# A change to a kernel

A Trainium2 kernel in raw Bass for eight cores. Each change is traced through the code before it is run; then its result is given, and at the end why.

## The inputs

From the reference program:

~~~python
D_MODEL = 1024
BATCH = 8
SEQ = 2048
DEPTH = 1
DEC_BATCH = 128
DEC_SEQ = 8
PAST_LEN = 16384
PAGE_SIZE = 128
MIX_WIDTH = D_MODEL
CONV_DIM = MIX_WIDTH // 2
CONV_GROUPS = 8
CONV_K = 3
HEADS_B = 8
HEAD_DIM_B = (MIX_WIDTH - CONV_DIM) // HEADS_B
CHUNK_DIM = HEADS_B * HEAD_DIM_B
CHUNK = 128
D_FF = ((8 * D_MODEL // 3 + 127) // 128) * 128
PLE_DIM = 256
IN_COLS = 3 * CONV_DIM + 2 * CHUNK_DIM
EPS = 1e-6
kernel_name = "hymba_conv_gmlp_macaron_step"
def setup_inputs(seed: int = 0) -> dict:
    key = jax.random.key(seed)
    ks = iter(jax.random.split(key, 40))
    f32 = jnp.float32
    def nrm(shape, scale):
        return jax.random.normal(next(ks), shape, f32) * scale
    def gain(shape):
        return 1.0 + 0.05 * jax.random.normal(next(ks), shape, f32)
    d = {}
    d["x_prompt"] = nrm((BATCH, SEQ, D_MODEL), 1.0)
    d["x_sample"] = nrm((DEC_BATCH, DEC_SEQ, D_MODEL), 1.0)
    d["p_prompt"] = nrm((DEPTH, BATCH, SEQ, PLE_DIM), 1.0)
    d["p_sample"] = nrm((DEPTH, DEC_BATCH, DEC_SEQ, PLE_DIM), 1.0)
    d["state_conv"] = nrm((DEPTH, DEC_BATCH, CONV_K - 1, CONV_DIM), 1.0)
    d["ffn1_pre_g"] = gain((DEPTH, D_MODEL))
    d["ffn1_post_g"] = gain((DEPTH, D_MODEL))
    d["ffn1_w_gate"] = nrm((DEPTH, D_MODEL, D_FF), D_MODEL ** -0.5)
    d["ffn1_w_up"] = nrm((DEPTH, D_MODEL, D_FF), D_MODEL ** -0.5)
    d["ffn1_w_down"] = nrm((DEPTH, D_FF, D_MODEL), D_FF ** -0.5)
    d["mix_pre_g"] = gain((DEPTH, D_MODEL))
    d["mix_post_g"] = gain((DEPTH, D_MODEL))
    d["w_in"] = nrm((DEPTH, D_MODEL, IN_COLS), D_MODEL ** -0.5)
    d["conv_w"] = nrm((DEPTH, CONV_K, CONV_DIM), CONV_K ** -0.5)
    d["v_norm_g"] = gain((DEPTH, HEADS_B, HEAD_DIM_B))
    d["w_s"] = nrm((DEPTH, HEADS_B, CHUNK, CHUNK), CHUNK ** -0.5)
    d["b_s"] = 1.0 + nrm((DEPTH, HEADS_B, CHUNK), 0.1)
    d["out_g_a"] = gain((DEPTH, CONV_DIM))
    d["out_g_b"] = gain((DEPTH, CHUNK_DIM))
    d["w_out"] = nrm((DEPTH, MIX_WIDTH, D_MODEL), MIX_WIDTH ** -0.5)
    d["ffn2_pre_g"] = gain((DEPTH, D_MODEL))
    d["ffn2_post_g"] = gain((DEPTH, D_MODEL))
    d["ffn2_w_gate"] = nrm((DEPTH, D_MODEL, D_FF), D_MODEL ** -0.5)
    d["ffn2_w_up"] = nrm((DEPTH, D_MODEL, D_FF), D_MODEL ** -0.5)
    d["ffn2_w_down"] = nrm((DEPTH, D_FF, D_MODEL), D_FF ** -0.5)
    d["ple_w_gate"] = nrm((DEPTH, D_MODEL, D_MODEL), D_MODEL ** -0.5)
    d["ple_w_proj"] = nrm((DEPTH, PLE_DIM, D_MODEL), PLE_DIM ** -0.5)
    d["ple_post_g"] = gain((DEPTH, D_MODEL))
    return d
~~~

## The kernel

This version passes the check below.

~~~python
import numpy as np
import concourse.bass as bass
import concourse.mybir as mybir
from concourse.bass_utils import run_bass_kernel_spmd
F32 = mybir.dt.float32
BF16 = mybir.dt.bfloat16
AF = mybir.ActivationFunctionType
ALU = mybir.AluOpType
AX = mybir.AxisListType
NCORES = 8
D = 1024
FF = 2816
NFF = 22
SEQ = 2048
NSAMP = 128
NTOK = SEQ + NSAMP
WMAX = 1152
PLE = 256
EPS = 1e-6
NSLOT = 8
SLOT_EL = 4096
NFILL = 44
BIGF = 13824
G1POST, GMPRE, GMPOST, G2PRE, G2POST, GPLE = range(6)
NGAIN = 6
CW, CGV, CGA, CGB, CG1 = 0, 12, 16, 20, 24
NGC = 32
_COLLECT = None
_USED = None
class Ev:
    __slots__ = ("sem", "val", "key", "idx")
    def __init__(self, sem, val, key, idx=None):
        self.sem, self.val, self.key, self.idx = sem, val, key, idx
def _flat(evs, out):
    for e in evs:
        if e is None:
            continue
        if isinstance(e, (list, tuple)):
            _flat(e, out)
        else:
            out.append(e)
    return out
class Eng:
    def __init__(self, nc, e, name):
        self.e, self.name = e, name
        self.sem = nc.alloc_semaphore("sem_" + name)
        self.n = 0
        self.idx = 0
        self.seen = {}
    def wait(self, *evs):
        best = {}
        for ev in _flat(evs, []):
            if ev.key not in best or best[ev.key].val < ev.val:
                best[ev.key] = ev
        for ev in best.values():
            if self.seen.get(ev.key, 0) >= ev.val:
                continue
            self.e.wait_ge(ev.sem, ev.val)
            self.seen[ev.key] = ev.val
            if _COLLECT is not None and ev.idx is not None:
                _COLLECT.add((ev.key, ev.idx))
    def mark(self, ins):
        self.idx += 1
        if _USED is not None and (self.name, self.idx) not in _USED:
            return Ev(self.sem, self.n, self.name, self.idx)
        self.n += 1
        ins.then_inc(self.sem, 1)
        return Ev(self.sem, self.n, self.name, self.idx)
class DmaSem:
    def __init__(self, nc, name):
        self.sem = nc.alloc_semaphore(name)
        self.name = name
        self.n = 0
    def add(self, ins):
        self.n += 16
        ins.then_inc(self.sem, 16)
        return Ev(self.sem, self.n, self.name)
class Bank:
    def __init__(self, ap):
        self.t = ap
        self.free = []
class Pass:
    def __init__(self, idx, rows, tiles, sample):
        self.idx, self.rows, self.tiles, self.sample = idx, rows, tiles, sample
        self.nb = len(rows)
    def blocks(self, ti):
        c0, w = self.tiles[ti]
        return list(range(c0 // 128, (c0 + w) // 128))
PASSES = [
    Pass(0, [128 * b for b in range(8)] + [SEQ], [(0, 384), (384, 384), (768, 384)], 8),
    Pass(1, [1024 + 128 * b for b in range(8)], [(0, 512), (512, 512)], None),
]
def build_program():
    nc = bass.Bass("TRN2", target_bir_lowering=False)
    def din(name, shape):
        return nc.dram_tensor(name, list(shape), F32, kind="ExternalInput").ap()
    def dout(name, shape):
        return nc.dram_tensor(name, list(shape), F32, kind="ExternalOutput").ap()
    x_d = din("x", [NTOK, D])
    xT_d = din("xT", [128, 8 * NTOK])
    pT_d = din("pT", [128, 2, NTOK])
    sc_d = din("sc", [128, 4, 32])
    gain_d = din("gain", [NGAIN, D])
    gcol_d = din("gcol", [128, NGC])
    gv_d = din("gv", [1, 512])
    w_d = din("w", [NFILL, 128, SLOT_EL])
    wsT_d = din("wsT", [128, 8, 128])
    wsS_d = din("wsS", [128, 8, 8])
    bs_d = din("bs", [2, 4, 128])
    y_d = dout("y", [NTOK, D])
    ncp_d = dout("ncp", [128, 8])
    ncs_d = dout("ncs", [128, 128])
    cvp_d = dout("cvp", [128, 512])
    cvs_d = dout("cvs", [128, 512])
    SP = Eng(nc, nc.sync, "sp")
    PE = Eng(nc, nc.tensor, "pe")
    ACT = Eng(nc, nc.scalar, "act")
    DVE = Eng(nc, nc.vector, "dve")
    POOL = Eng(nc, nc.gpsimd, "pool")
    h_t = nc.alloc_sbuf_tensor("h", [128, 9, D], F32)
    nT_t = nc.alloc_sbuf_tensor("nT", [128, 8, WMAX], BF16)
    big_t = nc.alloc_sbuf_tensor("big", [128, 2 * BIGF], BF16)
    ring_t = nc.alloc_sbuf_tensor("ring", [128, NSLOT, SLOT_EL], BF16)
    gain_t = nc.alloc_sbuf_tensor("gains", [128, 3, D], F32)
    zsc_t = nc.alloc_sbuf_tensor("zsc", [128, 2, D], F32)
    sg_t = nc.alloc_sbuf_tensor("sg", [128, 2, 512], F32)
    nbr_t = nc.alloc_sbuf_tensor("nbr", [128, 2, 8, 128], BF16)
    ones_t = nc.alloc_sbuf_tensor("ones", [128, 128], BF16)
    wmT_t = nc.alloc_sbuf_tensor("wmT", [128, 8, 128], BF16)
    wmTs_t = nc.alloc_sbuf_tensor("wmTs", [128, 8, 128], BF16)
    bbc_t = nc.alloc_sbuf_tensor("bbc", [128, 4, 128], F32)
    gc_t = nc.alloc_sbuf_tensor("gc", [128, NGC], F32)
    st_t = nc.alloc_sbuf_tensor("st", [128, 16, 4], F32)
    sv_t = nc.alloc_sbuf_tensor("sv", [128, 4, 3, 8], F32)
    carry_t = nc.alloc_sbuf_tensor("carry", [128, 4, 2], F32)
    sct_t = nc.alloc_sbuf_tensor("sct", [128, 4, 32], F32)
    ncv_t = sct_t
    bigf = big_t[:].bitcast(F32)
    hmid = big_t[:, 0:NFF * WMAX].rearrange("p (j s) -> p j s", j=NFF)
    ZR, YAB, MIXO = 0, 4608, 9216
    pT_v = bigf[:, 12672:12672 + 1152].bitcast(BF16).rearrange("p (k s) -> p k s", k=2)
    def nb(b, j0):
        return hmid[:, j0:j0 + 8, b * 128:(b + 1) * 128]
    def gb(b):
        i = b % 6
        return zsc_t[:, i - 4, :] if i >= 4 else bigf[:, 1024 * i:1024 * (i + 1)]
    ps = [nc.alloc_psum_tensor("ps%d" % i, [128, 1024], F32) for i in range(4)]
    banks = [Bank(ps[i // 2][:, 512 * (i % 2):512 * (i % 2) + 512]) for i in range(8)]
    rot = {"all": 0, "pair": 0, "tp": 0}
    def get_bank():
        b = banks[rot["all"] % 8]
        rot["all"] += 1
        assert b.free is not None
        PE.wait(b.free)
        b.free = None
        return b
    def get_tp():
        b = banks[6 + rot["tp"] % 2]
        rot["tp"] += 1
        assert b.free is not None
        PE.wait(b.free)
        b.free = None
        return b
    def get_pair():
        i = rot["pair"] % 3
        rot["pair"] += 1
        lo, hi = banks[2 * i], banks[2 * i + 1]
        assert lo.free is not None and hi.free is not None
        PE.wait(lo.free, hi.free)
        lo.free = hi.free = None
        return ps[i], lo, hi
    def mm_group(out_ap, pairs, wait=None, kwait=None):
        PE.wait(wait)
        n = len(pairs)
        ins = None
        for i, (l, r) in enumerate(pairs):
            if kwait is not None:
                PE.wait(kwait[i])
            ins = nc.tensor.matmul(out_ap, l, r, start=(i == 0), stop=(i == n - 1))
        return PE.mark(ins)
    def act(wait, **kw):
        ACT.wait(wait)
        return ACT.mark(nc.scalar.activation(**kw))
    def stt(wait, out, in0, scalar, in1, op0=ALU.mult, op1=ALU.mult):
        DVE.wait(wait)
        return DVE.mark(nc.vector.scalar_tensor_tensor(out=out, in0=in0, scalar=scalar, in1=in1, op0=op0, op1=op1))
    def tt(wait, out, in0, in1, op):
        DVE.wait(wait)
        return DVE.mark(nc.vector.tensor_tensor(out=out, in0=in0, in1=in1, op=op))
    def copy_v(wait, out, in_):
        DVE.wait(wait)
        return DVE.mark(nc.vector.tensor_copy(out, in_))
    slot_sem = [[DmaSem(nc, "slot%d_%d" % (i, hf)) for hf in range(2)] for i in range(NSLOT)]
    slot_rel = [None] * NSLOT
    fill_ev = {}
    wr = {"issued": 0, "used": 0, "limit": 2 * NFILL, "owed": 0}
    MAXFLY = 3
    FULL, HALF = SLOT_EL, SLOT_EL // 2
    FILL_W = [FULL] * 16 + [HALF] + [FULL] * 5 + [FULL] * 2 + [FULL] * 16 + [HALF] + [FULL] * 2 + [HALF]
    assert len(FILL_W) == NFILL
    def issue_next():
        f = wr["issued"]
        if f >= 2 * NFILL:
            return
        if f >= wr["limit"]:
            wr["owed"] += 1
            return
        s = f % NSLOT
        POOL.wait(slot_rel[s], fill_ev.get(f - MAXFLY))
        ev = []
        for o in range(0, FILL_W[f % NFILL], HALF):
            ev.append(slot_sem[s][o // HALF].add(
                nc.gpsimd.dma_start(out=ring_t[:, s, o:o + HALF], in_=w_d[f % NFILL, :, o:o + HALF])))
        fill_ev[f] = ev
        wr["issued"] += 1
    def hold_fills(n=0):
        wr["limit"] = wr["issued"] + n
    def pay_owed(wait, limit=2 * NFILL):
        POOL.wait(wait)
        wr["limit"] = limit
        n, wr["owed"] = wr["owed"], 0
        for _ in range(n):
            issue_next()
    def release(f, ev):
        slot_rel[f % NSLOT] = ev
        issue_next()
    def next_fill():
        f = wr["used"]
        wr["used"] += 1
        return f, fill_ev[f]
    def slot(f, kw, n):
        return ring_t[:, f % NSLOT, 0:kw * n].rearrange("p (k n) -> p k n", k=kw)
    gain_sem = [DmaSem(nc, "gain%d" % i) for i in range(3)]
    gain_ev = {}
    def gain_load(i, wait=None):
        if i >= 2 * NGAIN:
            return
        SP.wait(wait)
        gain_ev[i] = gain_sem[i % 3].add(nc.sync.dma_start(
            out=gain_t[:, i % 3, :], in_=gain_d[i % NGAIN:i % NGAIN + 1, :].broadcast_to([128, D])))
    def gain(i):
        return gain_t[:, i % 3, :]
    st_n = {"i": 0}
    def rstd_of(src, junk, wait, n, c=1.0):
        e = st_n["i"] % 16
        st_n["i"] += 1
        s = st_t[:, e, :]
        e1 = act(wait, out=junk, in_=src, func=AF.Square, accum_out=s[:, 0:1])
        e2 = act([e1], out=s[:, 1:2], in_=s[:, 0:1], func=AF.Ln, bias=c * EPS, scale=c / n)
        e3 = act([e2], out=s[:, 2:3], in_=s[:, 1:2], func=AF.Exp, scale=-0.5)
        return s[:, 2:3], e3
    nT_ev = {}
    t_sem = [DmaSem(nc, "t%d" % i) for i in range(2)]
    t_ev = [None, None]
    t_n = {"i": 0}
    def turn_buffer():
        i = t_n["i"] % 2
        return nbr_t[:, i, :, :], t_ev[i]
    def turn(b, src, wait):
        i = t_n["i"] % 2
        t_n["i"] += 1
        SP.wait(wait, t_ev[1 - i])
        nT_ev[b] = t_ev[i] = t_sem[i].add(
            nc.sync.dma_start(out=nT_t[:, :, b * 128:(b + 1) * 128], in_=src, transpose=True))
    h_ev = {}
    def pre(b, gi, dst, junk_wait=None):
        r, e3 = rstd_of(h_t[:, b, :], dst, [h_ev[b], junk_wait], D)
        e = stt([e3, gain_ev[gi]], dst, h_t[:, b, :].rearrange("p (k s) -> p k s", k=8), r,
                gain(gi).rearrange("p (k s) -> p k s", k=8))
        return e
    pc = {"ev": None}
    def pchain(ins):
        pc["ev"] = POOL.mark(ins)
        POOL.wait(pc["ev"])
        return pc["ev"]
    CB = 10368
    wst_v = bigf[:, CB:CB + 1024].rearrange("p (h s) -> p h s", h=8)
    wss_v = bigf[:, CB + 1024:CB + 1088].rearrange("p (h s) -> p h s", h=8)
    mask_v = bigf[:, CB + 1088:CB + 1216]
    mbd_v = bigf[:, CB + 1216:CB + 1344]
    h_sem = [DmaSem(nc, "h%d" % b) for b in range(9)]
    xt_sem = [DmaSem(nc, "xt%d" % i) for i in range(3)]
    hflat = h_t[:].rearrange("p b d -> p (b d)")
    XT = {(0, ti): hflat[:, 8 * c0:8 * (c0 + w)] for ti, (c0, w) in enumerate(PASSES[0].tiles)}
    XT[1, 0] = bigf[:, 8192:12288]
    XT[1, 1] = bigf[:, 4096:8192]
    xt_ev = {}
    def xt_load(P, ti, wait=None):
        c0, w = P.tiles[ti]
        SP.wait(wait)
        o = 8 * (c0 if P.idx == 0 else WMAX + c0)
        xt_ev[P.idx, ti] = xt_sem[ti].add(nc.sync.dma_start(out=XT[P.idx, ti], in_=xT_d[:, o:o + 8 * w]))
    def x_load(P, b, wait=None):
        SP.wait(wait)
        h_ev[b] = h_sem[b].add(nc.sync.dma_start(out=h_t[:, b, :], in_=x_d[P.rows[b]:P.rows[b] + 128, :]))
    c_sem = DmaSem(nc, "consts")
    gc_sem = DmaSem(nc, "gcol")
    xt_load(PASSES[0], 0)
    ev_gc = gc_sem.add(nc.sync.dma_start(out=gc_t[:], in_=gcol_d))
    ev_ones = pchain(nc.gpsimd.memset(ones_t[:], 1.0 / 512.0))
    pchain(nc.gpsimd.memset(mask_v, 1.0))
    pchain(nc.gpsimd.affine_select(out=mask_v, in_=mask_v, compare_op=ALU.is_ge, fill=0.0, base=0,
                                   pattern=[[1, 128]], channel_multiplier=-1))
    mbd3 = mbd_v.rearrange("p (q s) -> p q s", q=16)
    pchain(nc.gpsimd.memset(mbd_v, 1.0))
    pchain(nc.gpsimd.affine_select(out=mbd3, in_=mbd3, compare_op=ALU.is_ge, fill=0.0, base=0,
                                   pattern=[[-8, 16], [0, 8]], channel_multiplier=1))
    pchain(nc.gpsimd.affine_select(out=mbd3, in_=mbd3, compare_op=ALU.is_ge, fill=0.0, base=7,
                                   pattern=[[8, 16], [0, 8]], channel_multiplier=-1))
    pchain(nc.gpsimd.affine_select(out=mbd_v, in_=mbd_v, compare_op=ALU.is_ge, fill=0.0, base=0,
                                   pattern=[[1, 128]], channel_multiplier=-1))
    ev_pc = pchain(nc.gpsimd.memset(carry_t[:], 0.0))
    while wr["issued"] < NSLOT:
        issue_next()
    for ti in range(1, 3):
        xt_load(PASSES[0], ti, [fill_ev[ti - 1][0]])
    act([ev_ones], out=st_t[:, 0, 0:1], in_=ones_t[:, 0:1], func=AF.Ln)
    warm = banks[7]
    PE.wait(ev_ones)
    for _ in range(90):
        ins = nc.tensor.matmul(warm.t[:, 0:128], ones_t[:], ones_t[:], start=True, stop=True)
    warm.free = PE.mark(ins)
    const = {}
    def const_loads():
        c_sem.add(nc.sync.dma_start(out=wst_v, in_=wsT_d))
        c_sem.add(nc.sync.dma_start(out=wss_v, in_=wsS_d))
        c_sem.add(nc.sync.dma_start(out=sct_t[:], in_=sc_d))
        for hf in range(2):
            const["ev"] = c_sem.add(nc.sync.dma_start(out=bbc_t[64 * hf:64 * hf + 64, :, :],
                                                      in_=bs_d[hf:hf + 1, :, :].broadcast_to([64, 4, 128])))
    def late_consts():
        const["wm"] = tt([ev_pc, const["ev"]], wmT_t[:], wst_v, mask_v.unsqueeze(1).broadcast_to([128, 8, 128]),
                         ALU.mult)
        const["wms"] = tt([ev_pc, const["ev"]], wmTs_t[:].rearrange("p h (q t) -> p h q t", q=16),
                          wss_v.unsqueeze(2).broadcast_to([128, 8, 16, 8]),
                          mbd3.unsqueeze(1).broadcast_to([128, 8, 16, 8]), ALU.mult)
    def gcol(i):
        return gc_t[:, i:i + 1]
    sg_free = [None, None]
    sgc = {"i": 0}
    hm = {"ev": None}
    def gu_unit(P, f, fev, j0, ti, guard, hook=None):
        c0, w = P.tiles[ti]
        cols = slice(c0, c0 + w)
        evl = None
        for jj in range(2):
            j = j0 + jj
            sv = ring_t[:, f % NSLOT, 2048 * jj:2048 * jj + 2048]
            wg = sv[:, 0:1024].rearrange("p (k n) -> p k n", k=8)
            wu = sv[:, 1024:2048].rearrange("p (k n) -> p k n", k=8)
            kw = xn_ev.get((P.idx, ti))
            bg = get_bank()
            evg = mm_group(bg.t[:, 0:w], [(wg[:, k, :], nT_t[:, k, cols]) for k in range(8)],
                           wait=[fev[jj], [nT_ev[b] for b in P.blocks(ti)] if kw is None else None], kwait=kw)
            bu = get_bank()
            evl = mm_group(bu.t[:, 0:w], [(wu[:, k, :], nT_t[:, k, cols]) for k in range(8)])
            si = sgc["i"] % 2
            sgc["i"] += 1
            ev_s = act([evg, sg_free[si]], out=sg_t[:, si, 0:w], in_=bg.t[:, 0:w], func=AF.Silu)
            bg.free = ev_s
            hm["ev"] = tt([ev_s, evl, guard(j)], hmid[:, j, cols], bu.t[:, 0:w], sg_t[:, si, 0:w], ALU.mult)
            bu.free = hm["ev"]
            sg_free[si] = hm["ev"]
            if hook is not None and jj == hook[0]:
                hook[1]()
        return evl
    def gu_stage(P, heads, guard, hooks=None, order=None):
        hooks = hooks or {}
        hd = [next_fill() for _ in range(heads)]
        evl = None
        nt = len(P.tiles)
        for s, ti in order or [(s, ti) for ti in range(nt) for s in range(heads)]:
            f, fev = hd[s]
            evl = gu_unit(P, f, fev, 2 * s, ti, guard, hooks.get((s, ti)))
            if ti == nt - 1:
                release(f, evl)
        for s in range(heads, NFF // 2):
            f, fev = next_fill()
            for ti in range(nt):
                evl = gu_unit(P, f, fev, 2 * s, ti, guard, hooks.get((s, ti)))
            release(f, evl)
    xn_ev = {}
    def x_square(P, ti, wait=None):
        c0, w = P.tiles[ti]
        X = XT[P.idx, ti].rearrange("p (k s) -> p k s", k=8)
        sq = []
        for i in range(0, 8, 2):
            o = nT_t[:, i:i + 2, c0:c0 + w]
            if (P.idx, ti) == (0, 0) and i % 4:
                sq.append(tt([xt_ev[P.idx, ti]], o, X[:, i:i + 2, :], X[:, i:i + 2, :], ALU.mult))
            else:
                sq.append(act([xt_ev[P.idx, ti], wait], out=o, in_=X[:, i:i + 2, :], func=AF.Square))
        return sq
    def x_stat(P, ti, sq, bank_of):
        c0, w = P.tiles[ti]
        bank = bank_of()
        PE.wait(ev_ones)
        ins = None
        for k in range(8):
            PE.wait(sq[k // 2])
            ins = nc.tensor.matmul(bank.t[:, 0:w], ones_t[:], nT_t[:, k, c0:c0 + w], start=(k == 0), stop=(k == 7))
        ev = PE.mark(ins)
        e1 = act([ev], out=bank.t[:, 0:w], in_=bank.t[:, 0:w], func=AF.Ln, bias=EPS, scale=0.5)
        return bank, act([e1], out=bank.t[:, 0:w], in_=bank.t[:, 0:w], func=AF.Exp, scale=-0.5)
    def x_apply(P, ti, bank, e2):
        c0, w = P.tiles[ti]
        X = XT[P.idx, ti].rearrange("p (k s) -> p k s", k=8)
        out = []
        for k in range(8):
            out.append(stt([e2, ev_gc], nT_t[:, k, c0:c0 + w], X[:, k, :], gcol(CG1 + k), bank.t[:, 0:w]))
        bank.free = out[-1]
        xn_ev[P.idx, ti] = out
        return out[-1]
    zfree = [None, None]
    def post_stat(b, pair, ev, c, j0):
        pt, lo, hi = pair
        return rstd_of(pt[:].rearrange("p (k s) -> p k s", k=8), nb(b, j0), [ev], D, c)
    def post_apply(b, pair, st, gi):
        pt, lo, hi = pair
        zi = b % 2
        r, e3 = st
        DVE.wait(h_ev[b])
        e = stt([e3, gain_ev[gi], zfree[zi]], zsc_t[:, zi, :], pt[:], r, gain(gi))
        lo.free = hi.free = e
        h_ev[b] = zfree[zi] = tt([e], h_t[:, b, :], h_t[:, b, :], zsc_t[:, zi, :], ALU.add)
        return e
    def proj_block(P, b, nk, lhs, per, fl, wait, release_as_used):
        pair = get_pair()
        pt, lo, hi = pair
        PE.wait(wait)
        ins = None
        if release_as_used:
            for k in range(nk):
                f, fev = fl[k // per]
                PE.wait(fev)
                sv = slot(f, per, 1024) if (k // per) * per + per <= nk else slot(f, nk - (k // per) * per, 1024)
                for o, half in ((lo, 0), (hi, 1)):
                    ins = nc.tensor.matmul(o.t, lhs(k), sv[:, k % per, half * 512:half * 512 + 512],
                                           start=(k == 0), stop=(k == nk - 1))
                if k % per == per - 1 or k == nk - 1:
                    ev = PE.mark(ins)
                    release(f, ev)
            return pair, ev
        for o, half in ((lo, 0), (hi, 1)):
            for k in range(nk):
                f, fev = fl[k // per]
                PE.wait(fev)
                sv = ring_t[:, f % NSLOT, (k % per) * 1024 + half * 512:(k % per) * 1024 + half * 512 + 512]
                ins = nc.tensor.matmul(o.t, lhs(k), sv, start=(k == 0), stop=(k == nk - 1))
        return pair, PE.mark(ins)
    def tok_stage(P, nk, nfl, lhs, wait, gpost, c, lag, j0, pre_fn, hooks=None):
        fl = [next_fill() for _ in range(nfl)]
        pend = None
        for b in range(P.nb):
            last = b == P.nb - 1
            pair, ev = proj_block(P, b, nk, lambda k, b=b: lhs(b, k), 4, fl, wait(b), last)
            if hooks and b in hooks:
                hooks[b]()
            st = post_stat(b, pair, ev, c, j0)
            e = post_apply(b, pair, st, gpost)
            if lag == 1:
                pre_fn(b, ev)
            else:
                if pend is not None:
                    pre_fn(*pend)
                pend = (b, ev)
        if pend is not None:
            pre_fn(*pend)
        return e
    vo_sem = DmaSem(nc, "vo")
    gv_sem = DmaSem(nc, "gv")
    o_sem = DmaSem(nc, "small")
    cnt = {"sq": 0, "v": 0, "vn": 0}
    carry = {"ev": ev_pc}
    def mixer(P):
        nt = len(P.tiles)
        wm = max(w for _, w in P.tiles)
        zt = [bigf[:, ZR + i * 4 * (wm + 2):ZR + (i + 1) * 4 * (wm + 2)].rearrange("p (c s) -> p c s", c=4)
              for i in range(2)]
        zs = bigf[:, ZR + 3088:ZR + 3728].rearrange("p (c q s) -> p c q s", c=4, q=16)
        yab = bigf[:, YAB:YAB + 4 * WMAX].rearrange("p (c s) -> p c s", c=4)
        mixo = bigf[:, MIXO:MIXO + 4 * WMAX].rearrange("p (c s) -> p c s", c=4)
        vn = [bigf[:, ZR + 256 * i:ZR + 256 * (i + 1)].bitcast(BF16) for i in range(8)]
        sq = [bigf[:, ZR + 2048 + 256 * i:ZR + 2304 + 256 * i].bitcast(BF16) for i in range(4)]
        gvb = bigf[:, ZR + 3072:ZR + 3584]
        vout = bigf[:, ZR + 3584:ZR + 4096]
        sqv = [sg_t[:, i, :] for i in range(2)]
        fC, evC = next_fill()
        fH, evH = next_fill()
        def proj(f, fev, ti, c):
            c0, w = P.tiles[ti]
            b = get_bank()
            sv = slot(f, 8, 512)
            ev = mm_group(b.t[:, 0:w], [(sv[:, k, c * 128:(c + 1) * 128], nT_t[:, k, c0:c0 + w]) for k in range(8)],
                          wait=[fev, [nT_ev[x] for x in P.blocks(ti)]])
            return b, ev
        def parts(ti):
            c0, w = P.tiles[ti]
            smp = P.sample is not None and P.sample in P.blocks(ti)
            return c0, w, (w - 128 if smp else w), smp
        conv_ev = {}
        ev_zi = None
        e_carry = carry["ev"]
        evl = None
        for ti in range(nt):
            c0, w, wp, smp = parts(ti)
            z = zt[ti % 2]
            if ti == 0:
                ev_zi = copy_v([e_carry, ev_pc], z[:, :, 0:2], carry_t[:])
            if smp:
                ev_zs = copy_v([const["ev"]], zs[:, :, :, 0:2], sct_t[:].rearrange("p c (q s) -> p c q s", q=16))
            ca = []
            for c in range(4):
                b, evl = proj(fC, evC, ti, c)
                e = act([evl, conv_ev.get(ti - 2)], out=z[:, c, 2:2 + wp], in_=b.t[:, 0:wp], func=AF.Copy)
                if smp:
                    e = act(None, out=zs[:, c, :, 2:10], in_=b.t[:, wp:w].rearrange("p (q s) -> p q s", q=16),
                            func=AF.Copy)
                b.free = e
                ca.append(e)
            if ti == nt - 1:
                release(fC, evl)
            zev = []
            for c in range(4):
                b, evl = proj(fH, evH, ti, c)
                e = tt([evl, ca[c]], z[:, c, 2:2 + wp], b.t[:, 0:wp], z[:, c, 2:2 + wp], ALU.mult)
                if smp:
                    zv = zs[:, c, :, 2:10]
                    e = tt(None, zv, b.t[:, wp:w].rearrange("p (q s) -> p q s", q=16), zv, ALU.mult)
                b.free = e
                zev.append(e)
            if ti == nt - 1:
                release(fH, evl)
            if ti + 1 < nt:
                ev_zi2 = copy_v([zev[3], conv_ev.get(ti - 1)], zt[(ti + 1) % 2][:, :, 0:2], z[:, :, wp:wp + 2])
            else:
                e_carry = copy_v([zev[3]], carry_t[:], z[:, :, wp:wp + 2])
            ce = []
            for c in range(4):
                e = act([zev[c], ev_zi], out=yab[:, c, c0:c0 + wp], in_=z[:, c, 2:2 + wp], func=AF.Copy,
                        scale=gcol(CW + 8 + c))
                if smp:
                    e = act(None, out=yab[:, c, c0 + wp:c0 + w].rearrange("p (q s) -> p q s", q=16),
                            in_=zs[:, c, :, 2:10], func=AF.Copy, scale=gcol(CW + 8 + c))
                ce.append(e)
            for sh, kk in ((1, 1), (2, 0)):
                for c in range(4):
                    o = yab[:, c, c0:c0 + wp]
                    e = stt([ce[c], ev_zi], o, z[:, c, 2 - sh:2 - sh + wp], gcol(CW + kk * 4 + c), o,
                            ALU.mult, ALU.add)
                    if smp:
                        o = yab[:, c, c0 + wp:c0 + w].rearrange("p (q s) -> p q s", q=16)
                        e = stt([ev_zs], o, zs[:, c, :, 2 - sh:10 - sh], gcol(CW + kk * 4 + c), o, ALU.mult, ALU.add)
                    ce[c] = e
            conv_ev[ti] = ce
            if smp:
                e_ncv = copy_v([zev, ev_zs], ncv_t[:].rearrange("p c (q s) -> p c q s", q=16), zs[:, :, :, 8:10])
                SP.wait(e_ncv)
                o_sem.add(nc.sync.dma_start(out=ncs_d, in_=ncv_t[:].rearrange("p c s -> p (c s)")))
            if ti + 1 < nt:
                ev_zi = ev_zi2
        carry["ev"] = e_carry
        conv_all = [conv_ev[nt - 1], e_carry]
        if P.sample is not None:
            conv_all.append(e_ncv)
        if P.idx == 1:
            SP.wait(e_carry)
            o_sem.add(nc.sync.dma_start(out=ncp_d, in_=carry_t[:].rearrange("p c s -> p (c s)")))
        SP.wait(conv_all)
        ev_gv = gv_sem.add(nc.sync.dma_start(out=gvb, in_=gv_d.broadcast_to([128, 512])))
        fV, evV = next_fill()
        fB, evB = next_fill()
        fU, evU = next_fill()
        sq_free = [conv_all] * 4
        sqv_free = [None, None]
        vn_free = [None] * 8
        rs_free = zfree
        out_blk = P.sample if P.sample is not None else 7
        vo_ev = {"ev": None}
        y_ev = {}
        stat_pend = []
        norm_ev = {}
        def square(src, w, ev):
            i = cnt["sq"] % 4
            cnt["sq"] += 1
            e = act([ev, sq_free[i]], out=sq[i][:, 0:w], in_=src, func=AF.Square)
            return i, e
        def stat(sqs, w, bank_of=get_bank):
            bank = bank_of()
            for c, (i, e) in enumerate(sqs):
                PE.wait(e)
                ins = nc.tensor.matmul(bank.t[:, 0:w], ones_t[:], sq[i][:, 0:w], start=(c == 0), stop=(c == 3))
                sq_free[i] = PE.mark(ins)
            return bank, sq_free[i]
        def rstd_bc(bank, ev, dst, w, wait):
            e1 = act([ev, wait], out=dst[:, 0:w], in_=bank.t[:, 0:w], func=AF.Ln, bias=EPS, scale=1.0)
            bank.free = e1
            return act([e1], out=dst[:, 0:w], in_=dst[:, 0:w], func=AF.Exp, scale=-0.5)
        def vblock(b, vslots, prev):
            bank = get_bank()
            sv = slot(fV, 8, 512)
            ev = mm_group(bank.t, [(nT_t[:, k, b * 128:(b + 1) * 128], sv[:, k, :]) for k in range(8)],
                          wait=[evV, nT_ev[b]])
            i = cnt["v"] % 4
            qi = cnt["v"] % 2
            cnt["v"] += 1
            s = sv_t[:, i, :, :]
            e1 = act([ev, sqv_free[qi]], out=sqv[qi], in_=bank.t, func=AF.Square)
            DVE.wait(e1)
            e2 = DVE.mark(nc.vector.tensor_reduce(out=s[:, 0, :], in_=sqv[qi].rearrange("p (h d) -> p h d", h=8),
                                                  axis=AX.X, op=ALU.add))
            sqv_free[qi] = e2
            e3 = act([e2], out=s[:, 1, :], in_=s[:, 0, :], func=AF.Ln, bias=EPS, scale=1.0 / 64.0)
            e4 = act([e3], out=s[:, 2, :], in_=s[:, 1, :], func=AF.Exp, scale=-0.5)
            return b, bank, s, e4, ev
        def vfinish(b, bank, s, e4, ev):
            k = cnt["vn"] % 8
            cnt["vn"] += 1
            rb = s[:, 2, :].unsqueeze(2).broadcast_to([128, 8, 64])
            src = bank.t.rearrange("p (h d) -> p h d", h=8)
            e = tt([e4, vn_free[k], conv_all], vn[k].rearrange("p (h d) -> p h d", h=8), src, rb, ALU.mult)
            if b == out_blk:
                e5 = tt(None, vout.rearrange("p (h d) -> p h d", h=8), src, rb, ALU.mult)
                bank.free = e5
                e6 = tt([e5, ev_gv], vout, vout, gvb, ALU.mult)
                SP.wait(e6)
                vo_ev["ev"] = vo_sem.add(nc.sync.dma_start(out=cvs_d if P.sample is not None else cvp_d, in_=vout))
            else:
                bank.free = e
            return k, e
        def norm_tile(ti, bank_of=get_bank):
            c0, w = P.tiles[ti]
            par = ti % 2
            ra, rb = zsc_t[:, par, 0:512], zsc_t[:, par, 512:1024]
            ya, yb, ev_u = y_ev[ti]
            e_b = rstd_bc(*stat(yb, w, bank_of), rb, w, rs_free[par])
            e = None
            for c in range(8):
                src = yab[:, c, c0:c0 + w] if c < 4 else mixo[:, c - 4, c0:c0 + w]
                e = stt([ya if c < 4 else e_b, ev_u], nT_t[:, c, c0:c0 + w], src, gcol(CGA + c if c < 4 else CGB + c - 4),
                        (ra if c < 4 else rb)[:, 0:w])
            rs_free[par] = e
            for b in P.blocks(ti):
                norm_ev[b] = e
        for ti in range(nt):
            c0, w, wp, smp = parts(ti)
            blks = P.blocks(ti)
            vs = []
            prev = None
            for b in blks:
                cur = vblock(b, vs, prev)
                if prev is not None:
                    vs.append(vfinish(*prev))
                prev = cur
            vs.append(vfinish(*prev))
            if ti == nt - 1:
                release(fV, prev[4])
            if ti >= 1:
                norm_tile(ti - 1)
            sqa = []
            for c in range(4):
                b, evl = proj(fB, evB, ti, c)
                y = yab[:, c, c0:c0 + w]
                e = tt([evl], y, b.t[:, 0:w], y, ALU.mult)
                b.free = e
                sqa.append(square(y, w, e))
            if ti == nt - 1:
                hold_fills()
                release(fB, evl)
            for c in range(4):
                bank = get_bank()
                ins = None
                for i, b in enumerate(blks):
                    k, e = vs[i]
                    PE.wait(e, const["wms"] if b == P.sample else const["wm"])
                    wmx = wmTs_t if b == P.sample else wmT_t
                    for half in range(2):
                        hh = 2 * c + half
                        ins = nc.tensor.matmul(bank.t[64 * half:64 * half + 64, i * 128:(i + 1) * 128],
                                               vn[k][:, hh * 64:(hh + 1) * 64], wmx[:, hh, :], start=True, stop=True)
                evm = PE.mark(ins)
                npb = wp // 128
                e = stt([evm, const["ev"]], mixo[:, c, c0:c0 + wp].rearrange("p (n s) -> p n s", n=npb),
                        bank.t[:, 0:wp].rearrange("p (n s) -> p n s", n=npb), gcol(CGV + c),
                        bbc_t[:, c, :].unsqueeze(1).broadcast_to([128, npb, 128]), ALU.mult, ALU.add)
                if smp:
                    e = stt(None, mixo[:, c, c0 + wp:c0 + w].rearrange("p (q s) -> p q s", q=16),
                            bank.t[:, wp:w].rearrange("p (q s) -> p q s", q=16), gcol(CGV + c),
                            bbc_t[:, c, 0:8].unsqueeze(1).broadcast_to([128, 16, 8]), ALU.mult, ALU.add)
                bank.free = e
                mix_e = e
            for k, _ in vs:
                vn_free[k] = evm
            e_a = rstd_bc(*stat(sqa, w), zsc_t[:, ti % 2, 0:512], w, rs_free[ti % 2])
            sqb = []
            for c in range(4):
                b, evl = proj(fU, evU, ti, c)
                y = mixo[:, c, c0:c0 + w]
                e = tt([evl, mix_e], y, b.t[:, 0:w], y, ALU.mult)
                b.free = e
                sqb.append(square(y, w, e))
            y_ev[ti] = (e_a, sqb, evl)
        release(fU, evl)
        def tail():
            norm_tile(nt - 1, get_tp)
        return norm_ev, tail, vo_ev["ev"]
    pt_sem = DmaSem(nc, "pT")
    y_sem = [DmaSem(nc, "y%d" % b) for b in range(9)]
    out_ev = {}
    def ple(P, N, base, pT_ev, groups):
        fg = [next_fill() for _ in range(2)]
        fp, evp = next_fill()
        nxt = {"stt": None}
        h_free.clear()
        gate_ev = {}
        xs = {}
        if N is not None:
            xt_load(N, 0, [nT_ev[P.nb - 1]])
            xt_load(N, 1)
            pay_owed([nT_ev[P.nb - 1]], NFILL + 3)
        for gi, grp in enumerate(groups):
            lastg = gi == len(groups) - 1
            sig = {}
            for b in grp:
                pair, ev = proj_block(P, b, 8, lambda k, b=b: nT_t[:, k, b * 128:(b + 1) * 128], 4, fg, [nT_ev[b]],
                                      lastg and b == grp[-1])
                gate_ev[b] = ev
                if N is not None and gi == 2 and b == grp[0]:
                    xs["st"] = x_stat(N, 0, xs["sq"], get_tp)
                pt, lo, hi = pair
                e = act([ev, gb_guard(b)], out=gb(b), in_=pt[:], func=AF.Sigmoid)
                lo.free = hi.free = e
                sig[b] = e
                del nT_ev[b]
            zev = {}
            for b in grp:
                pair = get_pair()
                pt, lo, hi = pair
                PE.wait(evp, pT_ev)
                ins = None
                for o, half in ((lo, 0), (hi, 1)):
                    for k in range(2):
                        sv = ring_t[:, fp % NSLOT, k * 1024 + half * 512:k * 1024 + half * 512 + 512]
                        ins = nc.tensor.matmul(o.t, pT_v[:, k, b * 128:(b + 1) * 128], sv, start=(k == 0), stop=(k == 1))
                ev = PE.mark(ins)
                zev[b] = tt([ev, sig[b]], gb(b), pt[:], gb(b), ALU.mult)
                lo.free = hi.free = zev[b]
                if lastg and b == grp[-1]:
                    release(fp, ev)
            if N is not None and gi == 1:
                xs["sq"] = x_square(N, 0, [gate_ev[3]])
            st = {}
            for b in grp:
                st[b] = rstd_of(gb(b), sg_t[:].rearrange("p a s -> p (a s)"), [zev[b]], D)
            if N is not None and gi == 2:
                xs["ev"] = x_apply(N, 0, *xs["st"])
            for b in grp:
                r, e3 = st[b]
                e = stt([e3, gain_ev[base + GPLE]], gb(b), gb(b), r, gain(base + GPLE))
                nxt["stt"] = e
                e = tt([e], gb(b), gb(b), h_t[:, b, :], ALU.add)
                SP.wait(e)
                out_ev[b] = y_sem[b].add(nc.sync.dma_start(out=y_d[P.rows[b]:P.rows[b] + 128, :], in_=gb(b)))
                if N is not None and b < N.nb:
                    h_free[b] = e
        gain_load(base + GPLE + 3, [nxt["stt"]])
    guards = {"zsc": None}
    h_free = {}
    def gb_guard(b):
        return [guards["zsc"] if b % 6 >= 4 else None, out_ev.get(b - 6) if b >= 6 else None]
    x_apply(PASSES[0], 0, *x_stat(PASSES[0], 0, x_square(PASSES[0], 0), get_bank))
    def start_mid(ti):
        def f():
            x_apply(PASSES[0], ti, *x_stat(PASSES[0], ti, x_square(PASSES[0], ti), get_bank))
        return f
    def start_loads():
        SP.wait(fill_ev[3], xn_ev[0, 2][-1])
        gain_load(0)
        gain_load(1)
        for b in range(9):
            x_load(PASSES[0], b)
            if b == 2:
                const_loads()
        gain_load(2)
    def next_mid():
        e = x_apply(PASSES[1], 1, *x_stat(PASSES[1], 1, x_square(PASSES[1], 1), get_bank))
        SP.wait(e)
        for b in range(PASSES[1].nb):
            x_load(PASSES[1], b, [h_free[b]])
    for P in PASSES:
        base = P.idx * NGAIN
        N = PASSES[P.idx + 1] if P.idx == 0 else None
        def guard1(j, P=P):
            if P.idx == 0:
                return None
            lo, hi = j * 576 // 1024, (j * 576 + 575) // 1024
            evs = [out_ev.get(x + 6 if x < 3 else x) for x in range(lo, hi + 1) if x < 4]
            if hi >= 4:
                evs += [xn_ev[1, 1][-1], xn_ev[1, 0][-1]]
            return evs
        def guard_none(j):
            return None
        if P.idx == 0:
            gu_stage(P, 2, guard1, {(0, 0): (0, start_mid(1)), (1, 0): (1, start_mid(2)), (2, 0): (0, start_loads),
                                    (8, 0): (0, late_consts)},
                     [(0, 0), (0, 1), (1, 0), (1, 1), (0, 2), (1, 2)])
        else:
            gu_stage(P, 3, guard1, {(0, 0): (1, next_mid)})
        xn_ev.clear()
        def pre_mid(gi):
            def f(b, ev_d):
                dst, ev_t = turn_buffer()
                last_pre["ev"] = e = pre(b, gi, dst, [ev_d, ev_t])
                turn(b, dst, e)
            return f
        last_pre = {"ev": None}
        nT_ev.clear()
        hold_fills()
        tok_stage(P, NFF, 6, lambda b, k: hmid[:, k, b * 128:(b + 1) * 128], lambda b: [hm["ev"]],
                  base + G1POST, 4.0, 1, 14, pre_mid(base + GMPRE))
        pay_owed([nT_ev[P.nb - 1]])
        gain_load(base + G2PRE, [last_pre["ev"]])
        gain_load(base + G2POST, [last_pre["ev"]])
        norm_ev, tail, vo_last = mixer(P)
        ACT.wait(vo_last)
        nT_ev.clear()
        tok_stage(P, 8, 2, lambda b, k: nT_t[:, k, b * 128:(b + 1) * 128], lambda b: [norm_ev[b]],
                  base + GMPOST, 1.0, 3, 0, pre_mid(base + G2PRE), {0: tail})
        gain_load(base + GPLE, [last_pre["ev"]])
        gain_load(base + NGAIN + G1POST, [last_pre["ev"]])
        POOL.wait(vo_last, last_pre["ev"])
        w = P.tiles[-1][0] + P.tiles[-1][1]
        pT_ev = None
        for i, r0 in enumerate(sorted(set([P.rows[0]] + ([P.rows[8]] if P.nb == 9 else [])))):
            n = 1024 if i == 0 else 128
            pT_ev = pt_sem.add(nc.gpsimd.dma_start(out=pT_v[:, :, i * 1024:i * 1024 + n], in_=pT_d[:, :, r0:r0 + n]))
        pay_owed([nT_ev[P.nb - 1]])
        gu_stage(P, 3, guard_none)
        hold_fills(1)
        def cast(b, ev_d):
            dst, ev_t = turn_buffer()
            turn(b, dst, copy_v([h_ev[b], ev_t], dst, h_t[:, b, :].rearrange("p (k s) -> p k s", k=8)))
        nT_ev.clear()
        tok_stage(P, NFF, 6, lambda b, k: hmid[:, k, b * 128:(b + 1) * 128], lambda b: [hm["ev"]],
                  base + G2POST, 4.0, 1, 14, cast)
        gain_load(base + NGAIN + GMPRE, [h_ev[P.nb - 1]])
        guards["zsc"] = h_ev[P.nb - 1]
        groups = [[0, 1, 2], [3, 4, 5], [6, 7, 8]] if P.nb == 9 else [[0, 1, 2], [3, 4, 5], [6, 7]]
        ple(P, N, base, pT_ev, groups)
        if N is not None:
            pay_owed([xt_ev[1, 1]])
        zfree[0], zfree[1] = out_ev[4], out_ev[5]
    for ds in [o_sem, vo_sem] + y_sem:
        SP.wait(Ev(ds.sem, ds.n, ds.name))
    assert wr["used"] == 2 * NFILL and wr["issued"] == 2 * NFILL
    return nc
def build_two_pass():
    global _COLLECT, _USED
    _COLLECT, _USED = set(), None
    build_program()
    _USED, _COLLECT = _COLLECT, None
    try:
        return build_program()
    finally:
        _USED = None
_CACHE = {}
def kernel(**inputs):
    f32 = np.float32
    g = lambda k: np.asarray(inputs[k], dtype=f32)
    xp, xsm = g("x_prompt"), g("x_sample")
    pp, psm = g("p_prompt")[0], g("p_sample")[0]
    scv = g("state_conv")[0]
    def cols(v, n):
        return v.reshape(n, 128).T
    gcol = np.concatenate([cols(g("conv_w")[0], 12), cols(g("v_norm_g")[0], 4), cols(g("out_g_a")[0], 4),
                           cols(g("out_g_b")[0], 4), cols(g("ffn1_pre_g")[0], 8)], axis=1)
    gain = np.stack([g("ffn1_post_g")[0], g("mix_pre_g")[0], g("mix_post_g")[0],
                     g("ffn2_pre_g")[0], g("ffn2_post_g")[0], g("ple_post_g")[0]])
    W = np.zeros((NFILL, 128, SLOT_EL), f32)
    def kp(w):
        return w.reshape(w.shape[0] // 128, 128, w.shape[1]).transpose(1, 0, 2)
    def put(f, a):
        W[f, :, 0:a.shape[1] * a.shape[2]] = a.reshape(128, -1)
    def put_gu(f, wg, wu):
        a, b = kp(wg), kp(wu)
        for j in range(NFF):
            o = 2048 * (j % 2)
            W[f + j // 2, :, o:o + 1024] = a[:, :, j * 128:(j + 1) * 128].reshape(128, 1024)
            W[f + j // 2, :, o + 1024:o + 2048] = b[:, :, j * 128:(j + 1) * 128].reshape(128, 1024)
    def put_k4(f, w):
        a = kp(w)
        for s in range(0, a.shape[1], 4):
            put(f + s // 4, a[:, s:s + 4, :])
    put_gu(0, g("ffn1_w_gate")[0], g("ffn1_w_up")[0])
    put_k4(11, g("ffn1_w_down")[0])
    win = kp(g("w_in")[0])
    for i, blk in enumerate([1, 2, 4, 0, 3]):
        put(17 + i, win[:, :, blk * 512:(blk + 1) * 512])
    put_k4(22, g("w_out")[0])
    put_gu(24, g("ffn2_w_gate")[0], g("ffn2_w_up")[0])
    put_k4(35, g("ffn2_w_down")[0])
    put_k4(41, g("ple_w_gate")[0])
    put(43, kp(g("ple_w_proj")[0]))
    ws = g("w_s")[0]
    shared = {
        "gain": gain, "gcol": gcol, "gv": g("v_norm_g")[0].reshape(1, 512), "w": W,
        "wsT": ws.transpose(2, 0, 1),
        "wsS": np.tile(ws[:, 0:8, 0:8].transpose(2, 0, 1), (16, 1, 1)),
        "bs": g("b_s")[0].reshape(4, 2, 128).transpose(1, 0, 2),
    }
    shared = {k: np.ascontiguousarray(v, dtype=f32) for k, v in shared.items()}
    in_maps = []
    for c in range(NCORES):
        m = dict(shared)
        m["x"] = np.ascontiguousarray(np.concatenate([xp[c], xsm[16 * c:16 * c + 16].reshape(128, D)], axis=0))
        xT = m["x"].T.reshape(8, 128, NTOK).transpose(1, 0, 2)
        m["xT"] = np.ascontiguousarray(np.concatenate(
            [xT[:, :, [r + i for b in P.blocks(ti) for r in [P.rows[b]] for i in range(128)]].reshape(128, -1)
             for P in PASSES for ti in range(len(P.tiles))], axis=1))
        p = np.concatenate([pp[c], psm[16 * c:16 * c + 16].reshape(128, PLE)], axis=0)
        m["pT"] = np.ascontiguousarray(p.T.reshape(2, 128, NTOK).transpose(1, 0, 2))
        s = scv[16 * c:16 * c + 16].reshape(16, 2, 4, 128)
        m["sc"] = np.ascontiguousarray(s.transpose(3, 2, 0, 1).reshape(128, 4, 32))
        in_maps.append(m)
    if "nc" not in _CACHE:
        _CACHE["nc"] = build_two_pass()
    res = run_bass_kernel_spmd(_CACHE["nc"], in_maps, core_ids=list(range(NCORES)))
    R = res.results
    y_prompt = np.stack([np.asarray(R[c]["y"])[:SEQ] for c in range(NCORES)]).astype(f32)
    y_sample = np.concatenate([np.asarray(R[c]["y"])[SEQ:].reshape(16, 8, D) for c in range(NCORES)]).astype(f32)
    ncp = np.stack([np.asarray(R[c]["ncp"]).reshape(128, 4, 2).transpose(2, 1, 0).reshape(2, 512)
                    for c in range(NCORES)])[None].astype(f32)
    ncs = np.concatenate([np.asarray(R[c]["ncs"]).reshape(128, 4, 16, 2).transpose(2, 3, 1, 0).reshape(16, 2, 512)
                          for c in range(NCORES)])[None].astype(f32)
    cvp = np.stack([np.asarray(R[c]["cvp"]).reshape(128, 8, 64) for c in range(NCORES)])[None].astype(f32)
    cvs = np.concatenate([np.asarray(R[c]["cvs"]).reshape(16, 8, 8, 64) for c in range(NCORES)])[None].astype(f32)
    return (y_prompt, y_sample, ncp, ncs, cvp, cvs)
~~~

## The check

Each version is built for the chip and then run in the instruction-level simulator with its race detector on. The run must end, and the outputs must be finite and agree with the reference within bounds. A version can fail by a data race, a semaphore race, a deadlock, NaN or inf, wrong values, a read of memory that it has not written, or a refusal by the build. The simulator fills memory that was never written with NaN and refuses most reads of bytes that still belong to an earlier tile.

## Change 1, to the kernel above

~~~diff
--- before.py
+++ after.py
@@ -297,7 +297,9 @@
     gc_sem = DmaSem(nc, "gcol")
     xt_load(PASSES[0], 0)
     ev_gc = gc_sem.add(nc.sync.dma_start(out=gc_t[:], in_=gcol_d))
+    xt_load(PASSES[0], 1)
     ev_ones = pchain(nc.gpsimd.memset(ones_t[:], 1.0 / 512.0))
+    issue_next()
     pchain(nc.gpsimd.memset(mask_v, 1.0))
     pchain(nc.gpsimd.affine_select(out=mask_v, in_=mask_v, compare_op=ALU.is_ge, fill=0.0, base=0,
                                    pattern=[[1, 128]], channel_multiplier=-1))
@@ -312,14 +314,14 @@
     ev_pc = pchain(nc.gpsimd.memset(carry_t[:], 0.0))
     while wr["issued"] < NSLOT:
         issue_next()
-    for ti in range(1, 3):
-        xt_load(PASSES[0], ti, [fill_ev[ti - 1][0]])
+    xt_load(PASSES[0], 2, [fill_ev[1][0]])
     act([ev_ones], out=st_t[:, 0, 0:1], in_=ones_t[:, 0:1], func=AF.Ln)
-    warm = banks[7]
-    PE.wait(ev_ones)
-    for _ in range(90):
-        ins = nc.tensor.matmul(warm.t[:, 0:128], ones_t[:], ones_t[:], start=True, stop=True)
-    warm.free = PE.mark(ins)
+    def warm_up(n):
+        PE.wait(ev_ones, banks[7].free)
+        for _ in range(n):
+            ins = nc.tensor.matmul(banks[7].t[:, 0:128], ones_t[:], ones_t[:], start=True, stop=True)
+        banks[7].free = PE.mark(ins)
+    warm_up(120)
     const = {}
     def const_loads():
         c_sem.add(nc.sync.dma_start(out=wst_v, in_=wsT_d))
@@ -628,12 +630,15 @@
             else:
                 bank.free = e
             return k, e
-        def norm_tile(ti, bank_of=get_bank):
+        def norm_stat(ti, bank_of=get_bank):
+            c0, w = P.tiles[ti]
+            par = ti % 2
+            return rstd_bc(*stat(y_ev[ti][1], w, bank_of), zsc_t[:, par, 512:1024], w, rs_free[par])
+        def norm_apply(ti, e_b):
             c0, w = P.tiles[ti]
             par = ti % 2
             ra, rb = zsc_t[:, par, 0:512], zsc_t[:, par, 512:1024]
-            ya, yb, ev_u = y_ev[ti]
-            e_b = rstd_bc(*stat(yb, w, bank_of), rb, w, rs_free[par])
+            ya, _, ev_u = y_ev[ti]
             e = None
             for c in range(8):
                 src = yab[:, c, c0:c0 + w] if c < 4 else mixo[:, c - 4, c0:c0 + w]
@@ -656,7 +661,7 @@
             if ti == nt - 1:
                 release(fV, prev[4])
             if ti >= 1:
-                norm_tile(ti - 1)
+                e_b = norm_stat(ti - 1)
             sqa = []
             for c in range(4):
                 b, evl = proj(fB, evB, ti, c)
@@ -691,10 +696,13 @@
                 mix_e = e
             for k, _ in vs:
                 vn_free[k] = evm
-            e_a = rstd_bc(*stat(sqa, w), zsc_t[:, ti % 2, 0:512], w, rs_free[ti % 2])
+            if ti >= 1:
+                norm_apply(ti - 1, e_b)
             sqb = []
             for c in range(4):
                 b, evl = proj(fU, evU, ti, c)
+                if c == 1:
+                    e_a = rstd_bc(*stat(sqa, w), zsc_t[:, ti % 2, 0:512], w, rs_free[ti % 2])
                 y = mixo[:, c, c0:c0 + w]
                 e = tt([evl, mix_e], y, b.t[:, 0:w], y, ALU.mult)
                 b.free = e
@@ -702,7 +710,7 @@
             y_ev[ti] = (e_a, sqb, evl)
         release(fU, evl)
         def tail():
-            norm_tile(nt - 1, get_tp)
+            norm_apply(nt - 1, norm_stat(nt - 1, get_tp))
         return norm_ev, tail, vo_ev["ev"]
     pt_sem = DmaSem(nc, "pT")
     y_sem = [DmaSem(nc, "y%d" % b) for b in range(9)]
@@ -732,6 +740,8 @@
                 lo.free = hi.free = e
                 sig[b] = e
                 del nT_ev[b]
+            if N is not None and gi == 2:
+                xs["ev"] = x_apply(N, 0, *xs["st"])
             zev = {}
             for b in grp:
                 pair = get_pair()
@@ -752,8 +762,6 @@
             st = {}
             for b in grp:
                 st[b] = rstd_of(gb(b), sg_t[:].rearrange("p a s -> p (a s)"), [zev[b]], D)
-            if N is not None and gi == 2:
-                xs["ev"] = x_apply(N, 0, *xs["st"])
             for b in grp:
                 r, e3 = st[b]
                 e = stt([e3, gain_ev[base + GPLE]], gb(b), gb(b), r, gain(base + GPLE))
@@ -768,7 +776,9 @@
     h_free = {}
     def gb_guard(b):
         return [guards["zsc"] if b % 6 >= 4 else None, out_ev.get(b - 6) if b >= 6 else None]
-    x_apply(PASSES[0], 0, *x_stat(PASSES[0], 0, x_square(PASSES[0], 0), get_bank))
+    first = x_stat(PASSES[0], 0, x_square(PASSES[0], 0), get_bank)
+    warm_up(36)
+    x_apply(PASSES[0], 0, *first)
     def start_mid(ti):
         def f():
             x_apply(PASSES[0], ti, *x_stat(PASSES[0], ti, x_square(PASSES[0], ti), get_bank))
@@ -782,8 +792,11 @@
             if b == 2:
                 const_loads()
         gain_load(2)
+    nx = {}
+    def next_square():
+        nx["sq"] = x_square(PASSES[1], 1)
     def next_mid():
-        e = x_apply(PASSES[1], 1, *x_stat(PASSES[1], 1, x_square(PASSES[1], 1), get_bank))
+        e = x_apply(PASSES[1], 1, *x_stat(PASSES[1], 1, nx["sq"], get_bank))
         SP.wait(e)
         for b in range(PASSES[1].nb):
             x_load(PASSES[1], b, [h_free[b]])
@@ -805,7 +818,7 @@
                                     (8, 0): (0, late_consts)},
                      [(0, 0), (0, 1), (1, 0), (1, 1), (0, 2), (1, 2)])
         else:
-            gu_stage(P, 3, guard1, {(0, 0): (1, next_mid)})
+            gu_stage(P, 3, guard1, {(0, 0): (1, next_square), (1, 0): (1, next_mid)})
         xn_ev.clear()
         def pre_mid(gi):
             def f(b, ev_d):
~~~

### Trace

1. The diff, hunk by hunk.
 - Start: `xt_load(PASSES[0], 1)` goes out with no wait, and one `issue_next()` runs after the `ones_t` memset (ring slot 0, `slot0_*`). `xt_load(.., 2)` waits for `fill_ev[1][0]`.
 - `warm_up(n)` on bank 7: 120 matmuls, later 36 more.
 - `norm_tile` is split into `norm_stat` (ACT into `zsc_t[:, par, 512:1024]`) and `norm_apply` (DVE into `nT_t`). For `ti >= 1` the apply moves after the spatial matmuls.
 - `e_a = rstd_bc(*stat(sqa, w), ...)` moves from before the U loop to inside it, at `c == 1`. It touches `sq[0..3]`, one bank and `zsc_t[:, ti % 2, 0:512]`.
 - `tail` calls both halves.
 - `ple`: `x_apply(N, 0, ...)` moves ahead of the projection loop of group 2.
 - `first = x_stat(...)`, then `warm_up(36)`, then `x_apply`.
 - Pass 1: `next_square` at hook (0,0), `next_mid` at hook (1,0) with jj 0.

2. Start loads. `xt_load(.., 1)` writes `hflat[3072:6144]` and uses its own `xt_sem[1]`. Nothing earlier touches `h_t`. The early `issue_next()` takes f=0, slot 0, with `slot_rel[0]` None and `fill_ev.get(-3)` None. The `while wr["issued"] < NSLOT` loop then issues 1 to 7, and f=3 waits for fill 0 as before. `fill_ev[1]` exists before the third load names it. Closed.

3. Does the second `warm_up` break bank 7? On the first call `banks[7].free` is `[]`, which `_flat` drops. On the second it is a PE event, so PE waits for the increment of its own 120th matmul, already queued ahead; a completion increment attached to the matmul fires. `rot["all"]` is 1 after `x_stat` took bank 0, so bank 7 is not held by a group. Its next owner waits for the new `free` and begins with `start=True`. `first` holds bank 0, which the warm-up does not write. Closed by `banks[7].free = PE.mark(ins)`.

4. The norm split, with pass 0 and tiles 0, 1, 2.
 - ti=1: `norm_stat(0)` reads the `sqb` of tile 0 and writes `zsc_t[:,0,512:]` after `rs_free[0]`. The four B squares come later and wait for `sq_free`, which `norm_stat(0)` has just set. `norm_apply(0, e_b)` reads `zsc_t[:,0,:]`, `yab` and `mixo` columns 0:384, and writes `nT_t` columns 0:384. Its wait includes `ev_u`, the last U projection of tile 0.
 - ti=2: `e_a` writes `zsc_t[:,0,0:512]` with wait `rs_free[0]`, set by `norm_apply(0)` in ti=1. `norm_stat(1)` uses par 1.
 - Tail: `norm_stat(2)` writes par 0 after the same `rs_free[0]`.
 The mixer of tile 1 writes only columns 384:768 of `yab` and `mixo`, so the later apply sees tile 0 unchanged. Closed by `rs_free[par] = e` and the `ev_u` wait.

5. The moved `e_a`. Which `sq` slots are live when U runs? Pass 0, ti=0, with `cnt["sq"]` at 0:
 - B loop, c=0..3: `square(y, w, e)` takes i = 0, 1, 2, 3, waiting for `sq_free[i]` = `conv_all`. `sqa` = slots 0 to 3, `cnt["sq"]` = 4.
 - Spatial matmuls, four banks. They do not touch `sq` or `sq_free`.
 - U loop, c=0: `proj` gives `evl`. The `if c == 1` body is skipped. DVE writes `mixo[:, 0, ...]`. `sqb.append(square(y, w, e))` takes i = 4 % 4 = 0.
 In that `square`, `e = act([ev, sq_free[i]], out=sq[i][:, 0:w], ...)` waits for `sq_free[0]`, which is still `conv_all`. No `stat` has run in this mixer. ACT therefore writes `sq[0]` while the B square of channel block 0 still has to be read.
 - U loop, c=1: `proj` again, then `stat(sqa, w)`. Its first matmul does `PE.wait(e)` with the event of the B square of slot 0, then reads `sq[0][:, 0:w]`.

6. Does anything order that read with the ACT write of U c=0? The ACT write waits for a DVE event, which waits for PE's U c=0 projection. PE's `stat` matmul stands after the U c=1 projection, so the chain through DVE does not reach it: ACT may write before, during or after the read. In the other direction PE would need a wait on the ACT event of the new square. `PE.wait(e)` carries ACT values of B squares, all smaller. The remaining PE waits are bank frees. The bank sequence is B0..B3, four mixing banks, U0, U1, stat; U1 reuses the bank of B1 and stat that of B2. Both frees are DVE multiplies of the B loop, earlier than the new square. The four matmuls wait at most for B3's square. Nothing orders the pair.

7. Could it be harmless because the ring of four is saved by the old wait? Before the change `stat(sqa, w)` ran before the U loop, so `sq_free[0..3]` held its PE marks when U c=0 took slot 0. That guard has gone with the move: the event is created only at c=1, one square too late. For c=1, 2, 3 the squares do wait for the new marks, so only slot 0 is exposed. `sqb[0]` itself stays intact for the later `norm_stat`. Later tiles repeat it: `cnt["sq"]` grows by 8 a tile, so slot 0 is hit each time, and there `sq_free[0]` is the mark of `norm_stat(ti-1)`, which also precedes the B square.

8. Consequence in values. If ACT writes first, the variance of the conv branch adds the square of mixer channel block 0 in place of conv block 0: finite but wrong. If PE reads first, values are right. Either way the two accesses to `sq[0]` are unordered, and the detector is on. The Trainium skill's architecture page says engines run in parallel and synchronise only through semaphores, so position in the Python gives no order between ACT and PE.

9. The moved `x_apply(N, 0)` in group 2. It writes `nT_t` columns 0:512, whose squares were made after `gate_ev[3]` and read by `x_stat`, which its `e2` follows. It reads `XT[1,0]` = `bigf[8192:12288]`, outside the `gb` buffers at 0:4096. `e2` needs only PE work already queued, so no cycle arises. Closed.

10. Pass 1 hooks. `next_square` stands after ti=0 Silu waits on pass 1 matmuls, behind every gate matmul of pass 0 on PE. `next_mid` runs in unit (1,0), before the first ti=1 unit (0,1). `guard1` names `xn_ev[1, 1]` only from j=7 (7·576+575 = 4607, 4607//1024 = 4), while units so far have j ≤ 3. `hmid` rows to j=3 end at float 2304, below `XT[1,1]` at 4096. Closed.

11. Weighing. The start, warm-up, norm split, `ple` move and hooks close. The move of `stat(sqa)` behind the first U square leaves `sq[0]` with an ACT write and a PE read that no semaphore orders, from the first mixer tile of pass 0. It is missing on every schedule; wrong values are a possible consequence of the same fault. The forecast is a data race on `sq[0]`.

Verdict before the run: it fails with a data race (chance of passing: 3 in 100).

### Result

The version failed with a data race.

~~~text
RaceCondition: Single-core race (core 0)
WRITE(big) without proper synchronization with prior op READ(big) which is PE instruction #1921, but this WRITE is only synchronized with PE instructions through #1912.
Prior Instruction I-3261 :  PE Matmult out=[dt.float32@ps2_set:[[1024, 128], [1, 384]]] in=[dt.bfloat16@big_set+4096:[[27648, 128], [1, 384]], dt.bfloat16@ones_set:[[128, 128], [1, 128]]] start_tensor_calc=True stop_tensor_calc=False tile_size=(128, 128) tile_position=(0, 0) 
Current Instruction I-3249 : ACT Activation out=[dt.bfloat16@big_set+4096:[[27648, 128], [1, 384]]] in=[dt.float32@big_set+9216:[[13824, 128], [1, 384]], 0, 1, 0] func=ActivationFunctionType.Square  update:S[sem_act]++1
~~~

## Trying a fix

Step 5 found this fault. I-3249 is the ACT square of `mixo` block 0 (`big_set+9216`) into `sq[0]` (`big_set+4096`); I-3261, PE #1921, is the first matmul of `stat(sqa, w)`. #1912 ends U c=0; U c=1 fills #1913 to #1920. The repair needs the `stat` mark before that square.

~~~diff
--- before.py
+++ after.py
@@ -702,5 +702,5 @@
             for c in range(4):
                 b, evl = proj(fU, evU, ti, c)
-                if c == 1:
+                if c == 0:
                     e_a = rstd_bc(*stat(sqa, w), zsc_t[:, ti % 2, 0:512], w, rs_free[ti % 2])
                 y = mixo[:, c, c0:c0 + w]
~~~

The `stat` still follows a U projection, but its four marks now stand in `sq_free` before any U square takes a slot, in every tile and both passes. The bank count is unchanged: U0 takes the bank of B0 and `stat` that of B1, both with a recorded free. PE waits only for B squares, so no cycle forms. The norm split, `ple` move and hooks close on recount; a fault hidden behind the first message is the remaining risk. Chance of passing: 92 in 100.

The patched version passed the check.

The patched version passed the check and was not run on a chip. The patch cures the fault: all four `stat` marks now precede U's first square. It gives up one U projection between the B squares and `stat`, which now follows U c=0. In the forecast, "PE waits only for B squares" is false: `get_bank` also does `PE.wait(b.free)`, here a DVE event of the B loop, which closes no cycle. The other hunks were not tested alone.

## Why change 1 failed

The deciding rule, from the Trainium skill's architecture page, is that engines synchronise only through semaphores. When another engine reads a scratch slot, its new writer therefore needs a wait, direct or through a chain of waits, that places it after the last reader. Before the change, `stat` stood ahead of the U loop and put that mark in `sq_free` before `square` took the slot again. A chip could compute wrong variances; no chip run was made.

The trace in hindsight. The forecast was right, by the reported cause. Steps 5 and 6 decided it: slot 0 is taken again with `sq_free[0]` still `conv_all`, and no wait joins that write to the `stat` read.

Recounted for the failing version: U1 on B1's bank, `stat` on B2's bank (ps2), 8 squares a tile, 4607 // 1024 = 4, and `hmid` rows to j=3 ending at float 2304 all hold. Two details are false, and neither touches the forecast. Step 1 puts `next_mid` at jj 0, but `(1, 0): (1, next_mid)` with `jj == hook[0]` runs it at jj 1; its unit is still j 2 and 3, so step 10 stands. Step 2 says that nothing earlier touches `h_t`, but `xt_load(PASSES[0], 0)` writes `hflat[0:3072]`, which is disjoint from the new load.

The patched version leaves the start, the `ple` move, the hooks and the norm split untouched, so the check accepts them together with the patch. Wrong values as in step 8 were not shown by a run: the message lists the read as the prior operation.

To carry over. When a reduction that frees rotating scratch slots is moved past a later producer, count the slots live at that producer's first call and check that its free event, or another wait ahead of it, already covers the pending read and not only an older one.
